# A change to a kernel

A Trainium2 kernel in Tile. Each change is traced through the code before it is run; then its result is given, and at the end why.

## The inputs

From the reference program:

~~~python
D_MODEL = 1024
BATCH = 1
SEQ = 128
DEPTH = 2
DEC_BATCH = 1
DEC_SEQ = 256
PAST_LEN = 128
GRID_W = 64
N_HEADS = 8
QK_NOPE = 64
QK_ROPE = 32
V_HEAD = 64
KV_LORA = 256
Q_LORA = 384
MLA_W = N_HEADS * V_HEAD
LRU_W = 512
LRU_BLOCKS = 8
LRU_BD = LRU_W // LRU_BLOCKS
LRU_C = 8.0
CONV_W = 4
CONV_LEFT = 2
D_FF = 2816
IN_W = Q_LORA + KV_LORA + QK_ROPE + 2 * LRU_W
IN_SPLITS = (Q_LORA, Q_LORA + KV_LORA, Q_LORA + KV_LORA + QK_ROPE, Q_LORA + KV_LORA + QK_ROPE + LRU_W)
MIX_W = MLA_W + LRU_W
N_MOD = 9
ALPHA = (2.0 * DEPTH) ** 0.25
BETA = (8.0 * DEPTH) ** -0.25
ROPE_BASE = 10000.0
ATTN_SCALE = 1.0 / math.sqrt(QK_NOPE + QK_ROPE)
Q_BLOCK = 128
LN_EPS = 1e-5
RMS_EPS = 1e-6
kernel_name = "hybrid_mla_rglru_diffusion_step"
_drawn_inputs = setup_inputs
def setup_inputs(seed: int = 0) -> dict:
    key = jax.random.key(seed)
    ks = iter(jax.random.split(key, 32))
    f32 = jnp.float32
    def nrm(shape, s):
        return jax.random.normal(next(ks), shape, f32) * s
    lam_u = jax.random.uniform(next(ks), (DEPTH, 2, LRU_W), f32, 0.9, 0.999)
    return {
        "x_prompt": nrm((BATCH, SEQ, D_MODEL), 1.0),
        "x_sample": nrm((DEC_BATCH, DEC_SEQ, D_MODEL), 1.0),
        "cache_ckv": nrm((DEC_BATCH, DEPTH, PAST_LEN, KV_LORA), 1.0),
        "cache_krope": nrm((DEC_BATCH, DEPTH, PAST_LEN, QK_ROPE), 1.0),
        "state_lru": nrm((DEC_BATCH, DEPTH, 2, LRU_W), 0.5),
        "c": nrm((DEC_BATCH, D_MODEL), 1.0),
        "c_ctx": nrm((D_MODEL,), 1.0),
        "w_mod": nrm((DEPTH, D_MODEL, N_MOD * D_MODEL), 0.5 * D_MODEL ** -0.5),
        "b_mod": nrm((DEPTH, N_MOD * D_MODEL), 0.02),
        "ln_g": 1.0 + nrm((DEPTH, 3, D_MODEL), 0.02),
        "ln_b": nrm((DEPTH, 3, D_MODEL), 0.02),
        "w_ffn_up": nrm((DEPTH, 2, D_MODEL, 2 * D_FF), D_MODEL ** -0.5),
        "w_ffn_down": nrm((DEPTH, 2, D_FF, D_MODEL), BETA * D_FF ** -0.5),
        "w_in": nrm((DEPTH, D_MODEL, IN_W), D_MODEL ** -0.5),
        "q_norm_g": 1.0 + nrm((DEPTH, Q_LORA), 0.02),
        "kv_norm_g": 1.0 + nrm((DEPTH, KV_LORA), 0.02),
        "w_uq": nrm((DEPTH, Q_LORA, N_HEADS * (QK_NOPE + QK_ROPE)), Q_LORA ** -0.5),
        "w_ukv": nrm((DEPTH, KV_LORA, N_HEADS * (QK_NOPE + V_HEAD)), KV_LORA ** -0.5),
        "conv_w": nrm((DEPTH, CONV_W, LRU_W), CONV_W ** -0.5),
        "conv_b": nrm((DEPTH, LRU_W), 0.02),
        "lru_w_a": nrm((DEPTH, 2, LRU_BLOCKS, LRU_BD, LRU_BD), LRU_BD ** -0.5),
        "lru_b_a": nrm((DEPTH, 2, LRU_W), 0.1),
        "lru_w_x": nrm((DEPTH, 2, LRU_BLOCKS, LRU_BD, LRU_BD), LRU_BD ** -0.5),
        "lru_b_x": nrm((DEPTH, 2, LRU_W), 0.1),
        "lru_lambda": jnp.log(lam_u) - jnp.log1p(-lam_u),
        "w_o": nrm((DEPTH, MIX_W, D_MODEL), BETA * MIX_W ** -0.5),
    }
def setup_inputs(seed=0):
    import zlib
    import numpy as np
    out = dict(_drawn_inputs(seed))
    spreads = {}
    factors = {'cache_ckv': 8.0,
     'cache_krope': 8.0,
     'state_lru': 6.961,
     'q_norm_g': 8.0,
     'kv_norm_g': 2.802,
     'w_uq': 4.656,
     'lru_b_a': 2.804}
    for name, (base, spread) in spreads.items():
        noise = np.random.default_rng([zlib.crc32(name.encode()), seed]).standard_normal(out[name].shape)
        drawn = base * np.exp(spread * noise) if base else spread * noise
        out[name] = __import__('jax').numpy.asarray(drawn.astype(out[name].dtype))
    for name, factor in factors.items():
        out[name] = (out[name] * factor).astype(out[name].dtype)
    return out
~~~

## The kernel

This version passes the check below. Parts that the changes do not touch are left out, as marked.

~~~python
import math
from contextlib import ExitStack
import concourse.bass as bass
import concourse.tile as tile
from concourse import mybir
from concourse.masks import make_identity
from concourse._compat import with_exitstack
F32 = mybir.dt.float32
F32R = mybir.dt.float32r
AF = mybir.ActivationFunctionType
ALU = mybir.AluOpType
AX = mybir.AxisListType
PSUM = bass.MemoryType.PSUM
P = 128
D = 1024
KD = D // P
NC_TOK = 128
NL_TOK = 256
T = NC_TOK + NL_TOK
PAST = 128
DEPTH = 2
GRID_W = 64
H = 8
DN = 64
DR = 32
DV = 64
KV = 256
QL = 384
LW = 512
NLC = LW // P
LBD = 64
LRU_C = 8.0
CONV_W = 4
DFF = 2816
NF = DFF // P
O_CQ, O_KV, O_KR, O_UX, O_UG = 0, 384, 640, 672, 1184
N_MOD = 9
WM_AHEAD = 3
PIECE_AHEAD = 100
CHAIN_AHEAD = 200
ALPHA = (2.0 * DEPTH) ** 0.25
ATTN_SCALE = 1.0 / math.sqrt(DN + DR)
LN_EPS = 1e-5
RMS_EPS = 1e-6
ROPE_BASE = 10000.0
GELU_C = math.sqrt(2.0 / math.pi)
COND = ((0, NC_TOK), (NC_TOK, T))
HALF = KD // 2
def by_vector(*mods):
    return [([x], c, c + HALF, True) for x in mods for c in (0, HALF)]
def by_tensor(*mods):
    return [(list(mods), 0, KD, False)]
PUMPED = (by_vector((0, 2), (0, 3), (0, 4)) + by_tensor((0, 5)) + by_tensor((0, 6), (0, 7)) + by_tensor((0, 8), (1, 0))
          + by_vector((1, 1), (1, 3), (1, 4)) + by_tensor((1, 2)) + by_tensor((1, 5), (1, 6)) + by_tensor((1, 7), (1, 8)))
UP = [f for f in range(3, 21) if f % 3]
PLAN = ((UP, ()), (UP, ()), ((), ()), ((), ()))
NEXT_STEPS = (3, 3, 4, 3, 3)
MIX_STEPS = (14, 10)
@with_exitstack
def hybrid_step_kernel(ctx: ExitStack, tc: tile.TileContext, A):
    nc = tc.nc
    const = ctx.enter_context(tc.tile_pool(name="const", bufs=1))
    act = ctx.enter_context(tc.tile_pool(name="act", bufs=1))
    stage = ctx.enter_context(tc.tile_pool(name="stage", bufs=3))
    split_pool = ctx.enter_context(tc.tile_pool(name="split", bufs=3))
    wmp = ctx.enter_context(tc.tile_pool(name="wmp", bufs=3))
    tmp = ctx.enter_context(tc.tile_pool(name="tmp", bufs=2))
    ps_a = ctx.enter_context(tc.tile_pool(name="ps_a", bufs=4, space=PSUM))
    ps_g = ctx.enter_context(tc.tile_pool(name="ps_g", bufs=1, space=PSUM))
    ps_m = ctx.enter_context(tc.tile_pool(name="ps_m", bufs=3, space=PSUM))
    n_ps = [0]
    def acc_tile():
        n_ps[0] += 1
        return ps_a.tile([P, 512], F32, tag="acc", name=f"acc{n_ps[0]}")
    def misc_tile():
        n_ps[0] += 1
        return ps_m.tile([P, 512], F32, tag="ms", name=f"ms{n_ps[0]}")
    ident = const.tile([P, P], F32, name="ident")
    make_identity(nc, ident)
    ones32 = const.tile([P, 32], F32, name="ones32")
    nc.vector.memset(ones32, 1.0)
    mean_w = const.tile([P, P], F32, name="mean_w")
    nc.vector.memset(mean_w, 1.0 / D)
    zeros = const.tile([P, 6], F32, name="zeros")
    nc.vector.memset(zeros, 0.0)
    mhalf = const.tile([P, 4], F32, name="mhalf")
    nc.vector.memset(mhalf, -0.5)
    def selector(name, entries, n):
        t = const.tile([P, n], F32, name=name)
        nc.vector.memset(t, 0.0)
        for row, col, v in entries:
            nc.vector.memset(t[row : row + 1, col : col + 1], v)
        return t
    sel_kv = selector("sel_kv", [(0, 0, 1 / KV), (32, 0, 1 / KV)], 1)
    sel_q = selector("sel_q", [(0, 0, 1 / QL), (32, 0, 1 / QL), (64, 0, 1 / QL)], 1)
# ... lines 96 to 112 left out
    def load_small(gi):
        rows = sum(ap.shape[0] for _, ap in groups[gi])
        nat = tmp.tile([P, P], F32, tag="nat", name=f"nat{gi}")
        r = 0
        for _, ap in groups[gi]:
            nc.sync.dma_start(nat[r : r + ap.shape[0], :], ap)
            r += ap.shape[0]
        ps = misc_tile()
        nc.tensor.transpose(ps[:, :rows], nat[:rows, :], ident[:rows, :rows])
        t = const.tile([P, rows], F32, name=f"small{gi}")
        nc.vector.tensor_copy(t, ps[:, :rows])
# ... lines 124 to 128 left out
    sil = const.tile([P, KD, 32], F32, name="sil")
# ... lines 130 to 132 left out
    rows = const.tile([P, 2, 32], F32, name="rows")
# ... lines 134 to 136 left out
    modv = [const.tile([P, N_MOD, KD, 2], F32, name=f"modv{l}") for l in range(DEPTH)]
    class Pump:
        def __init__(self, groups):
            self.steps = []
            for gi, (mods, c0, c1, vector) in enumerate(groups):
                nk = 2 * KD // (len(mods) * (c1 - c0))
                self.steps += [(gi, mods, c0, c1, k, nk, vector) for k in range(0, KD, nk)]
            self.tiles, self.loaded, self.done, self.ready = {}, 0, 0, None
        def load(self, ahead):
            while self.loaded < min(len(self.steps), self.done + ahead):
                gi, mods, c0, c1, k, nk, _ = self.steps[self.loaded]
                wm = wmp.tile([P, 2 * D], F32, tag="wm", name=f"wm{gi}_{k}")
                w = (c1 - c0) * P
                joined = len(mods) > 1 and w == D and all(x == (mods[0][0], mods[0][1] + i) for i, x in enumerate(mods))
                parts = [(mods[0], len(mods) * w)] if joined else [(x, w) for x in mods]
                o = 0
                for (l, m), n in parts:
                    src = A["w_mod"][l, k * P : (k + nk) * P, m * D + c0 * P : m * D + c0 * P + n]
                    nc.sync.dma_start(wm[:, o : o + nk * n].rearrange("p (k c) -> p k c", k=nk),
                                      src.rearrange("(k p) c -> p k c", p=P))
                    o += nk * n
                self.tiles[self.loaded] = wm
                self.loaded += 1
        def step(self, n=1):
            for _ in range(n):
                self.finish()
                self.load(1)
                gi, mods, c0, c1, k0, nk, vector = self.steps[self.done]
                wm = self.tiles.pop(self.done)
                nm, ncc = len(mods), c1 - c0
                w = nm * ncc * P
                if k0 == 0:
                    self.ps, self.fresh, self.sum = ps_g.tile([P, 512], F32, tag="gm", name=f"gm{gi}"), True, None
                if vector:
                    self.add_vector(gi, wm[:, : nk * w].rearrange("p (k c) -> p k c", k=nk), k0)
                else:
                    wv = wm[:, : nk * w].rearrange("p (m k c) -> p k m c", m=nm, k=nk)
                    for kk in range(nk):
                        self.add_tensor(sil[:, k0 + kk, :], wv[:, kk].rearrange("p m (x g i) -> p g m x i", g=4, i=32),
                                        self.sum is None and k0 + kk == KD - 1)
                self.done += 1
                if k0 + nk == KD:
                    self.ready = (gi, mods, c0, c1)
                    if not vector:
                        self.finish()
        def finish(self):
            if self.ready is None:
                return
            gi, mods, c0, c1 = self.ready
            nm, ncc, self.ready = len(mods), c1 - c0, None
            if self.sum is not None:
                for r in range(2):
                    self.add_tensor(rows[:, r], self.sum[:, r].rearrange("p (m x g i) -> p g m x i", m=nm, g=4, i=32), r == 1)
            for i, (l, m) in enumerate(mods):
                tt = tmp.tile([P, ncc, 32], F32, tag="gmt", name=f"gmt{gi}{i}", bufs=1)
                nc.vector.transpose(tt.rearrange("p a b -> p (a b)"), self.ps[:, i * ncc * 32 : (i + 1) * ncc * 32])
                nc.vector.tensor_tensor(
                    modv[l][:, m, c0:c1], tt[:, :, 0:2],
                    vec[f"b_mod{l}"][:, m * KD + c0 : m * KD + c1].unsqueeze(2).to_broadcast([P, ncc, 2]), op=ALU.add)
        def add_tensor(self, lhsT, wv, stop):
            n = wv.shape[2] * wv.shape[3] * 32
            for g in range(4):
                nc.tensor.matmul(self.ps[32 * g : 32 * g + 32, :n], lhsT, wv[:, g], start=self.fresh, stop=stop)
            self.fresh = False
        def add_vector(self, gi, wv, k0):
            first = self.sum is None
            if first:
                self.sum = tmp.tile([P, 2, wv.shape[2]], F32, tag="gsum", name=f"gsum{gi}", bufs=1)
            for kk in range(wv.shape[1]):
                for r in range(2):
                    s = sil[:, k0 + kk, r : r + 1]
                    if first and kk == 0:
                        nc.vector.tensor_scalar_mul(self.sum[:, r], wv[:, kk], s)
                    else:
                        nc.vector.scalar_tensor_tensor(self.sum[:, r], wv[:, kk], s, self.sum[:, r], op0=ALU.mult, op1=ALU.add)
    pump = Pump([([(0, 0), (0, 1)], c, c + HALF, False) for c in (0, HALF)] + PUMPED)
    X = act.tile([P, KD, T], F32, name="X")
    def h_tiles(name):
        hh = act.tile([P, KD, T], F32R, tag="hh", name=f"hh_{name}")
        hl = act.tile([P, KD, T], F32R, tag="hl", name=f"hl_{name}")
        return hh, hl
    def load_x(pool):
        xn = []
        for i in range(T // P):
            xn.append(pool.tile([P, D], F32, name=f"xn{i}"))
            nc.sync.dma_start(xn[i], A["x_prompt"][0] if i == 0 else A["x_sample"][0, (i - 1) * P : i * P])
        for c in range(KD):
            ps = acc_tile()
            for i in range(T // P):
                nc.tensor.transpose(ps[:, i * P : (i + 1) * P], xn[i][:, c * P : (c + 1) * P], ident)
            nc.scalar.mul(X[:, c, :], ps[:, :T], ALPHA)
    def split_affine(hh, hl, c, G, B):
        h32 = tmp.tile([P, T], F32, tag="t1", bufs=3, name=f"h32_{n_ps[0]}_{c}")
        for r, (t0, t1) in enumerate(COND):
            nc.scalar.activation(hh[:, c, t0:t1], X[:, c, t0:t1], AF.Identity,
                                 bias=B[:, c, r : r + 1], scale=G[:, c, r : r + 1])
            if c % 2:
                nc.scalar.activation(h32[:, t0:t1], X[:, c, t0:t1], AF.Identity,
                                     bias=B[:, c, r : r + 1], scale=G[:, c, r : r + 1])
            else:
                nc.vector.tensor_scalar(h32[:, t0:t1], X[:, c, t0:t1], G[:, c, r : r + 1], B[:, c, r : r + 1],
                                        op0=ALU.mult, op1=ALU.add)
        nc.vector.tensor_tensor(hl[:, c, :], h32, hh[:, c, :].bitcast(F32), op=ALU.subtract)
    n_w = [0]
    def load_w(parts, turn=None):
        n_w[0] += 1
        ws = stage.tile([P, 2048], F32, tag="ws", name=f"ws{n_w[0]}")
        for view, src in parts:
            nc.sync.dma_start(view(ws), src)
        if turn is not None:
            turn(ws)
        return ws
    def load_rows(w, r0, nk, c0, ncol):
        def view(t):
            return t[:, : nk * ncol].rearrange("p (k c) -> p k c", c=ncol)
        return view(load_w([(view, w[r0 : r0 + nk * P, c0 : c0 + ncol].rearrange("(k p) c -> p k c", p=P))]))
    def piece(src):
        n_w[0] += 1
        _, a, b = src.shape
        parts = []
        for tag in ("wh", "wl"):
            t = split_pool.tile([P, 1024], F32R, tag=tag, name=f"{tag}{n_w[0]}")
            parts.append(t[:, : a * b].rearrange("p (a b) -> p a b", b=b))
        with tc.high_priority(offset=PIECE_AHEAD):
            nc.scalar.copy(parts[0], src)
            nc.vector.tensor_tensor(parts[1], src, parts[0].bitcast(F32), op=ALU.subtract)
        return parts
    def mm3(ps, wh, wl, xh, xl, start, stop):
        nc.tensor.matmul(ps, wh, xh, start=start, stop=False)
        nc.tensor.matmul(ps, wh, xl, start=False, stop=False)
        nc.tensor.matmul(ps, wl, xh, start=False, stop=stop)
    def product(ps, w, col, hh, hl, nk=KD):
        wh, wl = piece(w[:, :, col : col + P])
        for k in range(nk):
            mm3(ps, wh[:, k], wl[:, k], hh[:, k, :], hl[:, k, :], k == 0, k == nk - 1)
    def rstd_columns(ps, n, eps, name):
        v = tmp.tile([P, 4], F32, tag="v4", name=f"v_{name}")
        nc.vector.tensor_scalar(v[:, :n], ps, 1.0, eps, op0=ALU.mult, op1=ALU.add)
        r = tmp.tile([P, 4], F32, tag="r4", name=f"r_{name}")
        nc.gpsimd.tensor_tensor(r[:, :n], v[:, :n], mhalf[:, :n], op=ALU.pow)
        return r
    class Residual:
        broadcast = True
        def __init__(self, name, gate):
            self.name, self.gate = name, gate
            self.sums = [tmp.tile([P, T], F32, tag=f"sum{i}", name=f"sum{i}_{name}", bufs=1) for i in range(2)]
        def add(self, c, ps):
            last = c == KD - 1
            with tc.high_priority(offset=CHAIN_AHEAD) if last else ExitStack():
                for r, (t0, t1) in enumerate(COND):
                    nc.vector.scalar_tensor_tensor(X[:, c, t0:t1], ps[:, t0:t1], self.gate[:, c, r : r + 1], X[:, c, t0:t1],
                                                   op0=ALU.mult, op1=ALU.add)
                sq = self.sums[1]
                if c > 0:
                    sq = tmp.tile([P, T], F32, tag="sq", name=f"sq_{self.name}_{c}", bufs=3)
                nc.scalar.activation(sq, X[:, c, :], AF.Square)
            if c == 0:
                return
            if not last:
                nc.gpsimd.tensor_tensor(self.sums[0], X[:, 0, :] if c == 1 else self.sums[0], X[:, c, :], op=ALU.add)
                nc.gpsimd.tensor_tensor(self.sums[1], self.sums[1], sq, op=ALU.add)
                if c == KD - 2:
                    self.pt = misc_tile()
                    nc.tensor.matmul(self.pt[:, :6], mean_w, zeros, start=True, stop=False)
                    for j in range(2):
                        self.columns(j, self.sums[j])
                    if self.broadcast:
                        self.pm = misc_tile()
                        nc.tensor.matmul(self.pm[:, :T], mean_w, self.sums[0], start=True, stop=False)
            else:
                self.tail = (X[:, c, :], sq)
        def columns(self, j, src, stop=False):
            for i in range(T // P):
                nc.tensor.matmul(self.pt[:, 2 * i + j : 2 * i + j + 1], src[:, i * P : (i + 1) * P], mean_w[:, 0:1],
                                 start=False, stop=stop and i == T // P - 1)
        def moments(self):
            name = self.name
            with tc.high_priority(offset=CHAIN_AHEAD):
                self.columns(0, self.tail[0])
                self.columns(1, self.tail[1], stop=True)
                if self.broadcast:
                    nc.tensor.matmul(self.pm[:, :T], mean_w, self.tail[0], start=False, stop=True)
                mv = self.pt[:, :6].rearrange("p (a b) -> p a b", b=2)
                m2 = tmp.tile([P, 4], F32, tag="m2", name=f"m2_{name}")
                nc.scalar.activation(m2[:, :3], mv[:, :, 0], AF.Square)
                nc.vector.scalar_tensor_tensor(m2[:, :3], mv[:, :, 1], LN_EPS, m2[:, :3], op0=ALU.add, op1=ALU.subtract)
                rs = tmp.tile([P, 4], F32, tag="r4", name=f"r_{name}")
                nc.gpsimd.tensor_tensor(rs[:, :3], m2[:, :3], mhalf[:, :3], op=ALU.pow)
            return mv, rs
        def normalise(self):
            _, rs = self.moments()
            pm, pr = self.pm, misc_tile()
            for i in range(3):
                nc.tensor.matmul(pr[:, i * P : (i + 1) * P], rs[:, i : i + 1].to_broadcast([P, P]), ident, start=True, stop=True)
            for c in range(KD):
                nc.vector.tensor_tensor(X[:, c, :], X[:, c, :], pm[:, :T], op=ALU.subtract)
                nc.vector.tensor_tensor(X[:, c, :], X[:, c, :], pr[:, :T], op=ALU.mult)
                yield c
    class LastResidual(Residual):
        broadcast = False
        def __init__(self, name, gate):
            super().__init__(name, gate)
            t = [wmp.tile([P, 2 * D], F32, tag="wm", name=f"last{i}") for i in range(3)]
            self.rows = [t[0][:, :D], t[0][:, D:], t[1][:, :D]]
            self.g, self.b = t[2][:, :D], t[2][:, D:]
            l = DEPTH - 1
            nc.sync.dma_start(self.g, A["ln_g"][l, 2].partition_broadcast(P))
            nc.sync.dma_start(self.b, A["ln_b"][l, 2].partition_broadcast(P))
        def add(self, c, ps):
            super().add(c, ps)
            pt = misc_tile()
            for i in range(3):
                nc.tensor.transpose(pt[:, i * P : (i + 1) * P], X[:, c, i * P : (i + 1) * P], ident)
            for i in range(3):
                (nc.vector.tensor_copy if i == 2 else nc.scalar.copy)(self.rows[i][:, c * P : (c + 1) * P], pt[:, i * P : (i + 1) * P])
        def finish(self, dsts):
            mv, rs = self.moments()
            mean = tmp.tile([P, 4], F32, tag="v4", name=f"mean_{self.name}")
            nc.vector.tensor_copy(mean[:, :3], mv[:, :, 0])
            for i, dst in enumerate(dsts):
                r = self.rows[i]
                for h in range(2):
                    s = slice(h * D // 2, (h + 1) * D // 2)
                    nc.vector.scalar_tensor_tensor(r[:, s], r[:, s], mean[:, i : i + 1], self.g[:, s], op0=ALU.subtract, op1=ALU.mult)
                    nc.vector.scalar_tensor_tensor(r[:, s], r[:, s], rs[:, i : i + 1], self.b[:, s], op0=ALU.mult, op1=ALU.add)
                    nc.sync.dma_start(dst[:, s], r[:, s])
    def boundary_vectors(l, s, nl, nm):
        g = vec["ln_g"][:, (3 * l + s) * KD : (3 * l + s + 1) * KD]
        b = vec["ln_b"][:, (3 * l + s) * KD : (3 * l + s + 1) * KD]
        gb, bb = (x.unsqueeze(2).to_broadcast([P, KD, 2]) for x in (g, b))
        G = tmp.tile([P, KD, 2], F32, tag="G", name=f"G{l}{s}")
        B = tmp.tile([P, KD, 2], F32, tag="B", name=f"B{l}{s}")
        ag = tmp.tile([P, 2, KD], F32, tag="ag", name=f"ag{l}{s}")
        nc.vector.scalar_tensor_tensor(G, modv[nl][:, nm + 1], 1.0, gb, op0=ALU.add, op1=ALU.mult)
        nc.vector.scalar_tensor_tensor(B, modv[nl][:, nm + 1], 1.0, bb, op0=ALU.add, op1=ALU.mult)
        nc.vector.tensor_tensor(B, B, modv[nl][:, nm], op=ALU.add)
        nc.vector.tensor_scalar_mul(ag[:, 0], g, ALPHA)
        nc.vector.tensor_scalar_mul(ag[:, 1], b, ALPHA)
        return G, B, ag
    def next_input(res, l, s, nl, nm, steps):
        pump.step(steps)
        pump.finish()
        G, B, ag = boundary_vectors(l, s, nl, nm)
        hh, hl = h_tiles(f"{nl}{nm}")
        for c in res.normalise():
            split_affine(hh, hl, c, G, B)
        for c in range(KD):
            nc.gpsimd.tensor_scalar(X[:, c, :], X[:, c, :], ag[:, 0, c : c + 1], ag[:, 1, c : c + 1],
                                    op0=ALU.mult, op1=ALU.add)
        return hh, hl
    def ffn(l, s, hh, hl, up_steps, down_steps, first=None, residual=Residual):
        wu, wd = A["w_ffn_up"][l, s], A["w_ffn_down"][l, s]
        with tc.tile_pool(name=f"ffn{l}{s}", bufs=1) as fp:
            gh = fp.tile([P, NF, T], F32R, name=f"gh{l}{s}")
            gl = fp.tile([P, NF, T], F32R, name=f"gl{l}{s}")
            for j in range(NF // 2):
                if j == 0 and first is not None:
                    wg, wx = first
                else:
                    wg, wx = (load_rows(wu, 0, KD, o + 2 * P * j, 2 * P) for o in (0, DFF))
                for i in range(2):
                    f = 2 * j + i
                    pg, px = acc_tile(), acc_tile()
                    product(pg[:, :T], wg, i * P, hh, hl)
                    product(px[:, :T], wx, i * P, hh, hl)
                    a = tmp.tile([P, T], F32, tag="t1", bufs=3, name=f"a{l}{s}_{f}")
                    nc.scalar.activation(a, pg[:, :T], AF.Silu)
                    nc.vector.tensor_tensor(a, a, px[:, :T], op=ALU.mult)
                    nc.scalar.copy(gh[:, f, :], a)
                    nc.vector.tensor_tensor(gl[:, f, :], a, gh[:, f, :].bitcast(F32), op=ALU.subtract)
                    if f - 2 in up_steps:
                        pump.finish()
                    if f in up_steps:
                        pump.load(WM_AHEAD)
                        pump.step()
            m = 2 if s == 0 else 8
            pump.finish()
            gate = tmp.tile([P, KD, 2], F32, tag="gate", name=f"gate{l}{s}")
            nc.vector.tensor_scalar_mul(gate, modv[l][:, m], 0.5)
            res = residual(f"f{l}{s}", gate)
            for j in range(KD // 2):
                pp = [acc_tile(), acc_tile()]
                for f0, nf in ((0, 8), (8, 8), (16, 6)):
                    w = load_rows(wd, f0 * P, nf, 2 * P * j, 2 * P)
                    if 3 * j + f0 // 8 in down_steps:
                        pump.load(WM_AHEAD)
                        pump.step()
                    for i in range(2):
                        wh, wl = piece(w[:, :, i * P : (i + 1) * P])
                        for f in range(nf):
                            mm3(pp[i][:, :T], wh[:, f], wl[:, f],
                                gh[:, f0 + f, :], gl[:, f0 + f, :], f0 + f == 0, f0 + f == NF - 1)
                for i in range(2):
                    res.add(2 * j + i, pp[i])
        return res
    def token_scale(sq_chunks, sel, eps, name):
        st = misc_tile()
        n = len(sq_chunks)
        for g, sq in enumerate(sq_chunks):
            nc.tensor.matmul(st[32 * g : 32 * g + 32, :T], ones32, sq, start=True, stop=True)
        sb = tmp.tile([P, T], F32, tag="sum0", name=f"st_{name}", bufs=1)
        nc.vector.tensor_copy(sb[: 32 * n], st[: 32 * n, :T])
        pt = misc_tile()
        for i in range(3):
            nc.tensor.matmul(pt[:, i : i + 1], sb[: 32 * n, i * P : (i + 1) * P], sel[: 32 * n], start=True, stop=True)
        rs = rstd_columns(pt[:, :3], 3, eps, name)
        pr = misc_tile()
        for i in range(3):
            nc.tensor.matmul(pr[:, i * P : (i + 1) * P], rs[:, i : i + 1].to_broadcast([P, P]), ident, start=True, stop=True)
        return pr
    def mixer(l, hh, hl, steps):
        w_in = A["w_in"][l]
        with ExitStack() as es:
            def pool(name, **kw):
                return tc.tile_pool(name=f"{name}{l}", bufs=1, reuse_waits="tile", **kw)
            mp = es.enter_context(pool("mix"))
            kr = mp.tile([P, 512], F32, name=f"kr{l}")
            rr = mp.tile([P, T], F32, name=f"rr{l}")
            ckh = mp.tile([P, 2, 512], F32R, name=f"ckh{l}")
            ckl = mp.tile([P, 2, 512], F32R, name=f"ckl{l}")
            cqh = mp.tile([P, 3, T], F32R, name=f"cqh{l}")
            cql = mp.tile([P, 3, T], F32R, name=f"cql{l}")
            us = [mp.tile([P, T], F32, name=f"uc{l}{c}") for c in range(NLC)]
# ... lines 460 to 462 left out
            ckv = lp.tile([P, 2, 512], F32, name=f"ckv{l}")
            gw = load_gates(l)
            for c in range(NLC):
                if c % 2 == 0:
                    w = load_rows(w_in, 0, KD, O_UX + c * P, 2 * P)
                ps = acc_tile()
                product(ps[:, :T], w, (c % 2) * P, hh, hl)
                conv(l, c, us[c], ps)
            lru = lru_steps(l, lp, gw, us)
            nat = tmp.tile([P, KV], F32, tag="sq", bufs=3, name=f"cn{l}")
            nc.sync.dma_start(nat, A["cache_ckv"][0, l])
            natr = tmp.tile([P, DR], F32, tag="sq", bufs=3, name=f"crn{l}")
            nc.sync.dma_start(natr, A["cache_krope"][0, l])
            ps = misc_tile()
            for j in range(2):
                nc.tensor.transpose(ps[:, j * P : (j + 1) * P], nat[:, j * P : (j + 1) * P], ident)
            nc.tensor.transpose(ps[:DR, 2 * P : 3 * P], natr, ident)
            nc.scalar.copy(ckv[:, :, P : 2 * P], ps[:, : 2 * P].rearrange("p (a b) -> p a b", b=P))
            nc.scalar.copy(kr[64:96, P : 2 * P], ps[:DR, 2 * P : 3 * P])
            w = load_rows(w_in, 0, KD, O_KV, KV)
            sqs = []
            for j in range(2):
                ps = acc_tile()
                product(ps[:, :T], w, j * P, hh, hl)
                nc.scalar.copy(ckv[:, j, 0:P], ps[:, 0:P])
                nc.scalar.copy(ckv[:, j, 2 * P :], ps[:, P:T])
                sq = tmp.tile([P, T], F32, tag="sq", name=f"sqkv{l}{j}", bufs=3)
                nc.scalar.activation(sq, ps[:, :T], AF.Square)
                sqs.append(sq)
                next(lru)
            pr = token_scale(sqs, sel_kv, RMS_EPS, f"kv{l}")
            for j in range(2):
                g = vec["kv_g"][:, 2 * l + j : 2 * l + j + 1]
                for d0, (t0, t1) in ((0, COND[0]), (2 * P, COND[1])):
                    dst = ckv[:, j, d0 : d0 + t1 - t0]
                    nc.vector.scalar_tensor_tensor(dst, dst, g, pr[:, t0:t1], op0=ALU.mult, op1=ALU.mult)
            for j in range(2):
                nc.scalar.copy(ckh[:, j, :], ckv[:, j, :])
                nc.vector.tensor_tensor(ckl[:, j, :], ckv[:, j, :], ckh[:, j, :].bitcast(F32), op=ALU.subtract)
            ps = misc_tile()
            for j in range(2):
                nc.tensor.transpose(ps[:, j * P : (j + 1) * P], ckv[:, j, 0:P], ident)
            ob = tmp.tile([P, KV], F32, tag="sq", name=f"ob{l}", bufs=3)
            nc.scalar.copy(ob, ps[:, :KV])
            nc.sync.dma_start(A["o_ckv"][0, l], ob)
            def turn(ws):
                v = ws[:, : KD * P].rearrange("p (k c) -> p k c", c=P)
                nc.gpsimd.tensor_copy(v[:, :, 96:112], v[:, :, 80:96])
                nc.gpsimd.tensor_copy(v[:, :, 112:128], v[:, :, 64:80])
# ... lines 512 to 514 left out
            ps = acc_tile()
            product(ps[:, :T], w, 0, hh, hl)
            krm = tmp.tile([P, T], F32, tag="t1", bufs=3, name=f"krm{l}")
            nc.vector.tensor_tensor(krm[64:96], ps[96:128, :T], tab[96:128], op=ALU.mult)
            for d0, (t0, t1) in ((0, COND[0]), (2 * P, COND[1])):
                dst = kr[64:96, d0 : d0 + t1 - t0]
                nc.vector.tensor_tensor(dst, ps[64:96, t0:t1], tab[64:96, t0:t1], op=ALU.mult)
                nc.vector.tensor_tensor(dst, dst, krm[64:96, t0:t1], op=ALU.add)
            ps = misc_tile()
            nc.tensor.transpose(ps[:, :DR], kr[64:96, 0:P], ident[64:96, 64:96])
            ob = tmp.tile([P, DR], F32, tag="obr", name=f"obr{l}", bufs=1)
            nc.scalar.copy(ob, ps[:, :DR])
# ... lines 527 to 529 left out
            for j in range(3):
                if j % 2 == 0:
                    w = load_rows(w_in, 0, KD, O_CQ + j * P, 2 * P if j == 0 else P)
                ps = acc_tile()
                product(ps[:, :T], w, (j % 2) * P, hh, hl)
                g = vec["q_g"][:, 3 * l + j : 3 * l + j + 1]
                sq = tmp.tile([P, T], F32, tag="sq", name=f"sqq{l}{j}", bufs=3)
                nc.scalar.activation(sq, ps[:, :T], AF.Square)
                sqs.append(sq)
                h32 = tmp.tile([P, T], F32, tag="t1", bufs=3, name=f"cq32{l}{j}")
                nc.vector.tensor_scalar_mul(h32, ps[:, :T], g)
                nc.scalar.copy(cqh[:, j, :], h32)
                nc.vector.tensor_tensor(cql[:, j, :], h32, cqh[:, j, :].bitcast(F32), op=ALU.subtract)
                next(lru)
            pr = token_scale(sqs, sel_q, RMS_EPS, f"q{l}")
            nc.vector.tensor_tensor(rr, tab, pr[:, :T], op=ALU.mult)
            w_g = {}
            def gate_branch(c):
                if c % 2 == 0:
                    w_g[0] = load_rows(w_in, 0, KD, O_UG + c * P, 2 * P)
                ps = acc_tile()
                product(ps[:, :T], w_g[0], (c % 2) * P, hh, hl)
                s2 = tmp.tile([P, T], F32, tag="t1", bufs=3, name=f"gu{l}{c}")
                nc.scalar.activation(s2, ps[:, :T], AF.Square, scale=math.sqrt(0.044715))
                nc.vector.scalar_tensor_tensor(s2, s2, 1.0, ps[:, :T], op0=ALU.add, op1=ALU.mult)
                nc.scalar.activation(s2, s2, AF.Tanh, scale=GELU_C)
                nc.vector.scalar_tensor_tensor(s2, s2, 1.0, ps[:, :T], op0=ALU.add, op1=ALU.mult)
                nc.vector.scalar_tensor_tensor(us[c], us[c], 0.5, s2, op0=ALU.mult, op1=ALU.mult)
# ... lines 558 to 561 left out
            vt = qkv.tile([P, 4, H * DV], F32, name=f"vt{l}")
# ... lines 563 to 570 left out
            def turn_q(ws):
                v = ws[:, :1536].rearrange("p (x e) -> p x e", e=P)
                nc.gpsimd.tensor_copy(v[:, :, 96:112], v[:, :, 80:96])
                nc.gpsimd.tensor_copy(v[:, :, 112:128], v[:, :, 64:80])
            def keys(hf):
                kT[hf] = qkv.tile([P, 4, 512], F32, tag="kT", name=f"kT{l}{hf}")
                wh, wl = piece(w_kv[:, :, 0, 256 * hf : 256 * hf + 256])
                for j in range(2):
                    ps = acc_tile()
                    for k in range(2):
                        mm3(ps, wh[:, k, j * P : (j + 1) * P], wl[:, k, j * P : (j + 1) * P], ckh[:, k, :], ckl[:, k, :], k == 0, k == 1)
                    nc.vector.tensor_copy(kT[hf][0:64, 2 * j, :], ps[0:64])
                    nc.scalar.copy(kT[hf][0:64, 2 * j + 1, :], ps[64:128])
                for h in range(4):
                    nc.sync.dma_start(kT[hf][64:96, h, :], kr[64:96, :])
            def values():
                wh, wl = piece(w_kv[:, :, 1, :])
                for t in range(4):
                    ps = acc_tile()
                    for k in range(2):
                        mm3(ps, ckh[:, k, t * P : (t + 1) * P], ckl[:, k, t * P : (t + 1) * P], wh[:, k], wl[:, k], k == 0, k == 1)
                    (nc.scalar.copy if t % 2 else nc.vector.tensor_copy)(vt[:, t, :], ps)
            def queries(hf):
                qT[hf] = qkv.tile([P, 4, T], F32, tag="qT", name=f"qT{l}{hf}")
# ... lines 595 to 597 left out
                for j in range(4):
                    if j % 2 == 0:
                        wh, wl = piece(w[:, :, j * P : (j + 2) * P])
                    o = (j % 2) * P
                    ps = acc_tile()
                    for k in range(3):
                        mm3(ps[:, :T], wh[:, k, o : o + P], wl[:, k, o : o + P], cqh[:, k, :], cql[:, k, :], k == 0, k == 2)
                    t2 = tmp.tile([P, T], F32, tag="t1", bufs=3, name=f"qr2{l}{hf}{j}")
                    q = qT[hf][:, j]
# ... lines 607 to 617 left out
            for c in range(NLC):
                nc.scalar.copy(mh[:, 4 + c, :], us[c])
                nc.vector.tensor_tensor(ml[:, 4 + c, :], us[c], mh[:, 4 + c, :].bitcast(F32), op=ALU.subtract)
            early.close()
            sp = es.enter_context(pool("soft"))
            for hp in range(H // 2):
# ... lines 624 to 627 left out
                ops = ps_m.tile([P, 512], F32, tag="ms", name=f"pv{l}{hp}")
                pTs = []
                for e in range(2):
# ... lines 631 to 634 left out
                    mx = tmp.tile([P, 4], F32, tag="mx", name=f"mx{l}{h}")
                    for i, (q0, k0, k1) in enumerate(((0, 0, P), (P, P, 512), (2 * P, P, 512))):
                        nc.tensor.matmul(views[i], qT[hf][0:96, h % 4, q0 : q0 + P], kT[hf][0:96, h % 4, k0:k1], start=True, stop=True)
                        nc.vector.tensor_reduce(mx[:, i : i + 1], views[i], AX.X, ALU.max)
                    nc.vector.tensor_scalar_mul(mx[:, :3], mx[:, :3], -ATTN_SCALE)
                    pr_ = sp.tile([P, 896], F32, tag="p", name=f"p{l}{h}", bufs=2)
                    sm = tmp.tile([P, 4], F32, tag="sm", name=f"sm{l}{h}")
# ... lines 642 to 648 left out
                    pT = sp.tile([P, 896], F32, tag="pT", name=f"pT{l}{h}", bufs=2)
# ... lines 650 to 685 left out
    def conv(l, c, u, ps):
        def wk(k):
            i = (l * CONV_W + k) * NLC + c
            return vec["conv_w"][:, i : i + 1]
        nc.scalar.activation(u, ps[:, :T], AF.Identity, bias=vec["conv_b"][:, l * NLC + c : l * NLC + c + 1], scale=wk(2))
        for k in (0, 1, 3):
            s = k - 2
            for t0, t1 in COND:
                o0, o1 = max(t0, t0 - s), min(t1, t1 - s)
                nc.vector.scalar_tensor_tensor(u[:, o0:o1], ps[:, o0 + s : o1 + s], wk(k), u[:, o0:o1],
                                               op0=ALU.mult, op1=ALU.add)
    def load_gates(l):
# ... lines 698 to 705 left out
        ws = stage.tile([P, 2048], F32, tag="ws", name=f"wsg{l}")
        nc.gpsimd.memset(ws, 0.0)
        for view, src in ws_parts:
            nc.sync.dma_start(view(ws), src)
        return ws.rearrange("p (y c m) -> p y c m", y=4, c=NLC)
    def lru_steps(l, lp, gw, us):
        st = {}
        def gates(c):
            uh = lp.tile([P, T], F32R, tag="uch", name=f"uch{l}{c}")
            ul = lp.tile([P, T], F32R, tag="ucl", name=f"ucl{l}{c}")
# ... lines 716 to 718 left out
            tr, ti = (lp.tile([P, 2, T], F32, tag=n, name=f"{n}{l}{c}", bufs=2) for n in ("tr", "ti"))
# ... lines 720 to 726 left out
        def decay(c):
            tr, ti = st[c]
            av, s = (lp.tile([P, 2, T], F32, tag=n, name=f"{n}{l}{c}", bufs=b) for n, b in (("av", 1), ("s", 1)))
            for d in range(2):
                ix = (l * 2 + d) * NLC + c
                k = half_l[:, ix : ix + 1]
                nc.scalar.activation(av[:, d], tr[:, d], AF.Exp, bias=k, scale=k)
                nc.scalar.activation(tr[:, d], tr[:, d], AF.Tanh, bias=k, scale=k)
                nc.vector.scalar_tensor_tensor(ti[:, d], ti[:, d], 1.0, us[c], op0=ALU.add, op1=ALU.mult)
            nc.scalar.activation(s, av, AF.Square)
            nc.vector.scalar_tensor_tensor(tr, s, 1.0, tr, op0=ALU.add, op1=ALU.mult)
            st[c].append(av)
        def scan(c):
            tr, ti, av = st[c]
            nc.vector.tensor_tensor(ti, tr, ti, op=ALU.mult)
            for d in range(2):
                ix = (l * 2 + d) * NLC + c
                for t0, t1, init in ((0, P, 0.0), (P, T, vec["state"][:, ix : ix + 1])):
                    sl = slice(t0, t1) if d == 0 else slice(t1 - 1, t0 - 1 if t0 else None, -1)
                    nc.vector.tensor_tensor_scan(tr[:, d, sl], av[:, d, sl], ti[:, d, sl], init, op0=ALU.mult, op1=ALU.add)
                e = P - 1 if d == 0 else 0
                nc.scalar.copy(stf[:, ix : ix + 1], tr[:, d, e : e + 1])
            nc.vector.tensor_tensor(us[c], tr[:, 0], tr[:, 1], op=ALU.add)
# ... lines 750 to 765 left out
    G0 = const.tile([P, KD, 2], F32, name="G0")
    hh, hl = h_tiles("in")
    with tc.tile_pool(name="init", bufs=1, side="right", reuse_waits="tile") as ip:
# ... lines 769 to 779 left out
    tab = const.tile([P, T], F32, name="tab")
    nc.sync.dma_start(tab, A["tab"])
    stf = const.tile([P, DEPTH * 2 * NLC], F32, name="stf")
    hb = const.tile([P, 2, 16], F32, name="hb")
    nc.vector.tensor_scalar_mul(hb[:, 0], vec["b_a"], 0.5)
    nc.vector.tensor_scalar_mul(hb[:, 1], vec["b_x"], 0.5)
    half_l = const.tile([P, 16], F32, name="half_l")
    lam = vec["lam"]
    sp_t = [const.tile([P, 16], F32, name=f"spt{i}") for i in range(4)]
# ... lines 789 to 805 left out
        last = l + 1 == DEPTH
        res = ffn(l, 0, hh, hl, *PLAN[2 * l], first=first if l == 0 else None)
        hh, hl = next_input(res, l, 0, l, 3, NEXT_STEPS[3 * l])
        res = mixer(l, hh, hl, MIX_STEPS[l])
        hh, hl = next_input(res, l, 1, l, 6, NEXT_STEPS[3 * l + 1])
        res = ffn(l, 1, hh, hl, *PLAN[2 * l + 1], residual=LastResidual if last else Residual)
# ... lines 812 to 814 left out
    ps = misc_tile()
    nc.tensor.transpose(ps[:16, :P], stf, ident)
    so = tmp.tile([P, P], F32, tag="nat", name="so")
    nc.vector.tensor_copy(so[:16], ps[:16, :P])
    nc.sync.dma_start(A["o_state"].rearrange("b l d (r p) -> (b l d r) p", p=P), so[:16])
_INS = ["x_prompt", "x_sample", "cache_ckv", "cache_krope", "state_lru", "c", "c_ctx", "w_mod", "b_mod", "ln_g", "ln_b",
        "w_ffn_up", "w_ffn_down", "w_in", "q_norm_g", "kv_norm_g", "w_uq", "w_ukv", "conv_w", "conv_b", "lru_w_a",
        "lru_b_a", "lru_w_x", "lru_b_x", "lru_lambda", "w_o"]
_OUTS = [("o_prompt", (1, 128, 1024)), ("o_sample", (1, 256, 1024)), ("o_ckv", (1, 2, 128, 256)),
         ("o_krope", (1, 2, 128, 32)), ("o_state", (1, 2, 2, 512))]
def _constants():
# ... lines 826 to 832 left out
    tab[64:96, NC_TOK:] = np.tile(np.cos(ang).astype(np.float32).T, (2, 1))
# ... lines 834 to 837 left out
def kernel(**inputs):
# ... lines 839 to 845 left out
    data = {n: _np.ascontiguousarray(inputs[n]) for n in _INS}
    data.update(_constants())
    for name, a in data.items():
        arrays[f"in_{name}_dram"] = a
        aps[name] = nc.dram_tensor(f"in_{name}_dram", a.shape, _mybir.dt.from_np(a.dtype), kind="ExternalInput").ap()
    for name, shape in _OUTS:
        aps[name] = nc.dram_tensor(f"{name}_dram", shape, F32, kind="ExternalOutput").ap()
# ... lines 853 to 857 left out
~~~

## The check

Each version is built for the chip and then run in the instruction-level simulator with its race detector on. The run must end, and the outputs must be finite and agree with the reference within bounds. A version can fail by a data race, a semaphore race, a deadlock, NaN or inf, wrong values, a read of memory that it has not written, or a refusal by the build. The simulator fills memory that was never written with NaN and refuses most reads of bytes that still belong to an earlier tile. Tile gives a tile its slot at its first write; tiles of one tag take their slots in the order in which the code first writes them, while other ready work may be reordered; a deadlock over slots is found when the kernel is built.

## Change 1, to the kernel above

~~~diff
--- before.py
+++ after.py
@@ -225,11 +225,15 @@
             for i in range(T // P):
                 nc.tensor.transpose(ps[:, i * P : (i + 1) * P], xn[i][:, c * P : (c + 1) * P], ident)
             nc.scalar.mul(X[:, c, :], ps[:, :T], ALPHA)
-    def split_affine(hh, hl, c, G, B):
+    def split_affine(hh, hl, c, G, B, swift=False):
         h32 = tmp.tile([P, T], F32, tag="t1", bufs=3, name=f"h32_{n_ps[0]}_{c}")
         for r, (t0, t1) in enumerate(COND):
-            nc.scalar.activation(hh[:, c, t0:t1], X[:, c, t0:t1], AF.Identity,
-                                 bias=B[:, c, r : r + 1], scale=G[:, c, r : r + 1])
+            if swift and r == 0:
+                nc.vector.tensor_scalar(hh[:, c, t0:t1], X[:, c, t0:t1], G[:, c, r : r + 1], B[:, c, r : r + 1],
+                                        op0=ALU.mult, op1=ALU.add)
+            else:
+                nc.scalar.activation(hh[:, c, t0:t1], X[:, c, t0:t1], AF.Identity,
+                                     bias=B[:, c, r : r + 1], scale=G[:, c, r : r + 1])
             if c % 2:
                 nc.scalar.activation(h32[:, t0:t1], X[:, c, t0:t1], AF.Identity,
                                      bias=B[:, c, r : r + 1], scale=G[:, c, r : r + 1])
@@ -261,10 +265,14 @@
             nc.scalar.copy(parts[0], src)
             nc.vector.tensor_tensor(parts[1], src, parts[0].bitcast(F32), op=ALU.subtract)
         return parts
+    newest = {}
     def mm3(ps, wh, wl, xh, xl, start, stop):
         nc.tensor.matmul(ps, wh, xh, start=start, stop=False)
         nc.tensor.matmul(ps, wh, xl, start=False, stop=False)
-        nc.tensor.matmul(ps, wl, xh, start=False, stop=stop)
+        newest["product"] = nc.tensor.matmul(ps, wl, xh, start=False, stop=stop)
+    def fill(ins, n=1):
+        with tc.high_priority(offset=CHAIN_AHEAD), tc.issue_after(ins.ins):
+            pump.step(n)
     def product(ps, w, col, hh, hl, nk=KD):
         wh, wl = piece(w[:, :, col : col + P])
         for k in range(nk):
@@ -296,9 +304,9 @@
                 nc.gpsimd.tensor_tensor(self.sums[0], X[:, 0, :] if c == 1 else self.sums[0], X[:, c, :], op=ALU.add)
                 nc.gpsimd.tensor_tensor(self.sums[1], self.sums[1], sq, op=ALU.add)
                 if c == KD - 2:
-                    self.pt = misc_tile()
-                    nc.tensor.matmul(self.pt[:, :6], mean_w, zeros, start=True, stop=False)
+                    self.pt = [misc_tile() for _ in range(2)]
                     for j in range(2):
+                        nc.tensor.matmul(self.pt[j][:, :3], mean_w, zeros[:, :3], start=True, stop=False)
                         self.columns(j, self.sums[j])
                     if self.broadcast:
                         self.pm = misc_tile()
@@ -307,27 +315,37 @@
                 self.tail = (X[:, c, :], sq)
         def columns(self, j, src, stop=False):
             for i in range(T // P):
-                nc.tensor.matmul(self.pt[:, 2 * i + j : 2 * i + j + 1], src[:, i * P : (i + 1) * P], mean_w[:, 0:1],
-                                 start=False, stop=stop and i == T // P - 1)
-        def moments(self):
+                last = nc.tensor.matmul(self.pt[j][:, i : i + 1], src[:, i * P : (i + 1) * P], mean_w[:, 0:1],
+                                        start=False, stop=stop and i == T // P - 1)
+            return last
+        def moments(self, fills=0):
             name = self.name
+            if fills:
+                fill(newest["product"])
             with tc.high_priority(offset=CHAIN_AHEAD):
-                self.columns(0, self.tail[0])
-                self.columns(1, self.tail[1], stop=True)
+                self.columns(0, self.tail[0], stop=True)
                 if self.broadcast:
                     nc.tensor.matmul(self.pm[:, :T], mean_w, self.tail[0], start=False, stop=True)
-                mv = self.pt[:, :6].rearrange("p (a b) -> p a b", b=2)
+                mean = tmp.tile([P, 4], F32, tag="v4", name=f"mean_{name}")
+                nc.vector.tensor_copy(mean[:, :3], self.pt[0][:, :3])
                 m2 = tmp.tile([P, 4], F32, tag="m2", name=f"m2_{name}")
-                nc.scalar.activation(m2[:, :3], mv[:, :, 0], AF.Square)
-                nc.vector.scalar_tensor_tensor(m2[:, :3], mv[:, :, 1], LN_EPS, m2[:, :3], op0=ALU.add, op1=ALU.subtract)
+                nc.vector.tensor_tensor(m2[:, :3], mean[:, :3], mean[:, :3], op=ALU.mult)
+                last = self.columns(1, self.tail[1], stop=True)
+                nc.vector.scalar_tensor_tensor(m2[:, :3], self.pt[1][:, :3], LN_EPS, m2[:, :3], op0=ALU.add, op1=ALU.subtract)
                 rs = tmp.tile([P, 4], F32, tag="r4", name=f"r_{name}")
                 nc.gpsimd.tensor_tensor(rs[:, :3], m2[:, :3], mhalf[:, :3], op=ALU.pow)
-            return mv, rs
-        def normalise(self):
-            _, rs = self.moments()
+            if fills > 1:
+                fill(last)
+            return mean, rs
+        def normalise(self, fills):
+            _, rs = self.moments(fills)
             pm, pr = self.pm, misc_tile()
-            for i in range(3):
-                nc.tensor.matmul(pr[:, i * P : (i + 1) * P], rs[:, i : i + 1].to_broadcast([P, P]), ident, start=True, stop=True)
+            with tc.high_priority(offset=CHAIN_AHEAD):
+                for i in range(3):
+                    last = nc.tensor.matmul(pr[:, i * P : (i + 1) * P], rs[:, i : i + 1].to_broadcast([P, P]), ident,
+                                            start=True, stop=True)
+            if fills > 2:
+                fill(last, fills - 2)
             for c in range(KD):
                 nc.vector.tensor_tensor(X[:, c, :], X[:, c, :], pm[:, :T], op=ALU.subtract)
                 nc.vector.tensor_tensor(X[:, c, :], X[:, c, :], pr[:, :T], op=ALU.mult)
@@ -350,9 +368,7 @@
             for i in range(3):
                 (nc.vector.tensor_copy if i == 2 else nc.scalar.copy)(self.rows[i][:, c * P : (c + 1) * P], pt[:, i * P : (i + 1) * P])
         def finish(self, dsts):
-            mv, rs = self.moments()
-            mean = tmp.tile([P, 4], F32, tag="v4", name=f"mean_{self.name}")
-            nc.vector.tensor_copy(mean[:, :3], mv[:, :, 0])
+            mean, rs = self.moments()
             for i, dst in enumerate(dsts):
                 r = self.rows[i]
                 for h in range(2):
@@ -374,12 +390,11 @@
         nc.vector.tensor_scalar_mul(ag[:, 1], b, ALPHA)
         return G, B, ag
     def next_input(res, l, s, nl, nm, steps):
-        pump.step(steps)
         pump.finish()
         G, B, ag = boundary_vectors(l, s, nl, nm)
         hh, hl = h_tiles(f"{nl}{nm}")
-        for c in res.normalise():
-            split_affine(hh, hl, c, G, B)
+        for c in res.normalise(steps):
+            split_affine(hh, hl, c, G, B, swift=c == 0)
         for c in range(KD):
             nc.gpsimd.tensor_scalar(X[:, c, :], X[:, c, :], ag[:, 0, c : c + 1], ag[:, 1, c : c + 1],
                                     op0=ALU.mult, op1=ALU.add)
~~~

### Trace

1. The hunks, in order.
- `split_affine` gains `swift`. With it, columns 0..127 of `hh[:, c]` are written by `nc.vector.tensor_scalar` rather than by ScalarE.
- `mm3` stores its last matmul in `newest`. The new `fill` runs `pump.step(n)` under high priority and `issue_after`.
- `Residual.add` makes `self.pt` two `ms` tiles of three columns each, where there was one tile of six.
- `columns` writes `self.pt[j][:, i:i+1]` and returns the last matmul.
- `moments` copies the mean to SBUF (tag `v4`), squares it on VectorE, and places up to two fills.
- `normalise` takes `fills` and raises the priority of the `pr` matmuls.
- `LastResidual.finish` uses the returned `mean`.
- `next_input` drops `pump.step(steps)` from its head and passes `steps` to `normalise`, which runs after `boundary_vectors`.

2. `swift`: the output is `hh[:, 0, 0:128]`, F32R in SBUF, with fp32 input and two `[P, 1]` fp32 scalars. VectorE can write this; `piece` already writes an F32R tile from VectorE through `parts[1]`. The later subtract reads `hh[:, c, :].bitcast(F32)`, so `hl` absorbs whatever the rounding is. The two halves of `hh[:, 0]` are disjoint. Closed.

3. Accumulation groups. For j = 0, 1 the matmul on `zeros[:, :3]` with `start=True` writes columns 0..2 of its own bank, and `columns` adds with `start=False`. The Trainium skill (PSUM) states that `first_mm` clears the bits of the whole bank over the written quadrants. Could the second start destroy the first group? `self.pt[0]` and `self.pt[1]` are separate `[P, 512]` fp32 tiles, one 2 KiB bank each, so it cannot. `zeros` is `[P, 6]`, so `[:, :3]` is in bounds.

4. Slots of `ms` (three). At c = 6 the tiles `pt[0]`, `pt[1]` and `pm` take all three. `pr` is the fourth and first written after `rs`. `rs` depends on `mean`, whose copy is the last read of `pt[0]`, so a slot is free by then. In `LastResidual` there is no `pm`; the transpose tiles of c = 6 and c = 7 can share the third slot, since the first is emptied by copies that depend on nothing later. Slots come from a free pool. No cycle appears. PSUM stays at 4 + 1 + 3 = 8 banks.

5. `moments`: `mean` is written from `pt[0][:, :3]` before `m2` reads it. `m2 = (pt[1] + LN_EPS) - m2` reads one PSUM input. GpSimd reads `m2` and `mhalf`, both in SBUF, so the ban on GpSimd touching PSUM is kept. `v4` has two slots and `mean` is short-lived. `finish` receives a tile holding the values formerly copied there. Closed.

6. Fill counts: `fills=3` gives one fill in `moments` start, one at its end, and `fill(last, 1)`. `fills=4` gives 1 + 1 + 2. The totals equal `steps`. `newest["product"]` is set by earlier `mm3` calls. `pump.step` calls `self.load(1)` first, so a tile exists in `self.tiles` for each step.

7. The moved steps: is every `modv` column that `boundary_vectors` reads still written earlier? It reads `modv[nl][:, nm + 1]` and `modv[nl][:, nm]`. The steps per group follow from `nk = 2 * KD // (len(mods) * (c1 - c0))`.
- Initial two groups of (0,0),(0,1): nk = 2, 4 steps each, end at 8.
- (0,2), (0,3), (0,4) by vector: nk = 4, two halves of 2 steps each, end at 12, 16, 20.
- (0,5): nk = 2, end at 24.
- (0,6),(0,7): nk = 1, end at 32.
- (0,8),(1,0): end at 40.
- (1,1), (1,3), (1,4): end at 44, 48, 52.
- (1,2): end at 56.
- (1,5),(1,6): end at 64.
- (1,7),(1,8): end at 72.

8. Consumption: `UP` has 12 entries (4, 5, 7, 8, ..., 19, 20). The sum is 8 + 12 + 12 + (3+3+4+3+3) + (14+10) = 72, which matches the list exactly. The calls in `mixer` are left out, but the total fits its `MIX_STEPS`.

9. First boundary, `next_input(res, 0, 0, 0, 3, 3)`: done = 20, reads (0,3),(0,4), ended at 20 and finished. Fine. Second, `(0, 1, 0, 6, 3)`: done = 20 + 3 + 14 = 37, reads (0,6),(0,7), ended at 32. Fine. The fills bring it to 40, so the gate (0,8) is ready. The third call is left out; by then done = 52, and (1,0),(1,1) ended at 40 and 44. Its four fills end (1,2) at 56, in time for the gate of `ffn(1, 0)`.

10. Fourth, `(1, 0, 1, 3, 3)`: done = 56, reads (1,3),(1,4), ended at 52. Fine. Fifth, `(1, 1, 1, 6, 3)`: done = 56 + 3 + 10 = 69. It reads (1,6), ended at 64, and (1,7), which ends only at 72. Formerly `pump.step(3)` came first and reached 72. Now `pump.finish()` finds `self.ready` as None, and `boundary_vectors` issues `nc.vector.scalar_tensor_tensor(G, modv[nl][:, nm + 1], 1.0, gb, ...)` on `modv[1][:, 7]`.

11. Could an omitted line have advanced the pump further? The three fills still follow, and each executes `self.steps[self.done]`. That list has 72 entries and its last eight belong to (1,7),(1,8). Three more valid steps therefore mean that the group was unfinished at the read. Its only visible write is the `tensor_tensor` into `modv[l][:, m, c0:c1]` in `Pump.finish`, reached when `k0 + nk == KD`. Tile orders a read against earlier-traced writes, so a write traced later cannot supply it. `modv1` has its own place in `const` and no printed line fills it beforehand.

12. Weighing: the other places close. On every schedule, the second layer's boundary before its last FFN reads 8 × 2 values per partition of `modv[1][:, 7]` that nobody has written. These bytes hold the simulator's NaN, and G and B would inherit it, but the unwritten read is met first. The forecast is a read of never-written memory, with NaN as the alternative label for the same fault.

Verdict before the run: it reads memory that it has not written, or goes out of bounds (chance of passing: 3 in 100).

### Result

The version read memory that it had not written, or went out of bounds.

~~~text
RuntimeError: Attempt to read data for sbuf tensor modv1_122 (id: 18) accessed memory that's uninitialized
~~~

## Trying a fix

Step 10 found it: `modv1_122` is `modv[1]`, whose column 7 `boundary_vectors` reads at 69 of 72 steps. The message's `id: 18` merely identifies the tensor. The read must follow the fills inside `normalise`, before the first `split_affine`; this keeps every fill.

~~~diff
--- before.py
+++ after.py
@@ -391,8 +391,9 @@
         return G, B, ag
     def next_input(res, l, s, nl, nm, steps):
-        pump.finish()
-        G, B, ag = boundary_vectors(l, s, nl, nm)
         hh, hl = h_tiles(f"{nl}{nm}")
         for c in res.normalise(steps):
+            if c == 0:
+                pump.finish()
+                G, B, ag = boundary_vectors(l, s, nl, nm)
             split_affine(hh, hl, c, G, B, swift=c == 0)
         for c in range(KD):
~~~

`normalise` runs all fills before yielding 0, so the fifth boundary reaches 72 and `Pump.finish` writes `modv[1][:, 7]` before it is read. Step totals and buffer sizes stay the same. G, B and `ag` still precede their first uses. The remaining risk is a second fault in the reordered high-priority fills or in the left-out mixer lines, hidden until now by this read; the printed slot orders show none. Chance of passing: 86 in 100.

The patched version passed the check.

The run confirms that reading G and B's inputs after the fills cures the fault; it says nothing of a chip, where the patched version was not run. All fills remain. It gives up the early trace of `boundary_vectors` at all five boundaries, though four had their entries ready. At the fifth boundary the third fill is the step that completes (1,7), so with these groups and shares the read there must follow all the fills. A different grouping or share of steps could also serve. No other printed boundary needs mending.

## Why change 1 failed

The deciding rule is the order of tracing: a modulation must be traced to completion before its reader, since a write traced later is only ordered behind that read. Before the change, `pump.step(steps)` at the head of `next_input` protected the last boundary by completing the joint group first. A chip would be harmed too: G and B would be built from whatever bytes the unwritten entry held (not run).

The trace in hindsight. Step 10 decided it. The recount agrees: 8 + 12 + 3 + 14 + 3 + 12 + 4 + 3 + 10 = 69. The opening 8 steps and the `mixer` calls lie on left-out lines; step 8 admits only the latter. Step 11 removes that dependence: three valid fills must still follow within 72 steps, so the eight-step group cannot be finished at the read. Step 12 left NaN as another label; the message settles that the unwritten read comes first. The patched version keeps the split `pt`, the `swift` write and the fills, so the doubts closed in steps 2 to 6 raised nothing in the simulator.

To carry over. When background work that fills a table is moved past a reader of that table, count the steps done at every such reader and compare each with the step at which the entry's group ends, and see that the group's result is written before the read; a group that joins an early-needed entry with a later one can end too late for the first.
